# A change to a kernel

A Trainium2 kernel in raw Bass. Each change is traced through the code before it is run; then its result is given, and at the end why.

## The inputs

From the reference program:

~~~python
D_MODEL = 1024
BATCH = 1
SEQ = 512
DEPTH = 1
MEM_LEN = 256
HEAD_DIM = 64
ATTN_WIDTH = D_MODEL // 2
N_Q_HEADS = ATTN_WIDTH // HEAD_DIM
N_KV_HEADS = N_Q_HEADS // 4
Q_PER_KV = N_Q_HEADS // N_KV_HEADS
WINDOW = 128
BLOCK = 128
CONV_CH = D_MODEL // 4
CONV_WIDTH = 31
MEM_WIDTH = D_MODEL // 4
N_MEM_HEADS = MEM_WIDTH // HEAD_DIM
MIX_WIDTH = ATTN_WIDTH + CONV_CH + MEM_WIDTH
ROPE_THETA = 500000.0
ROPE_DIM = HEAD_DIM // 4
D_FF = 256 * math.ceil(8 * D_MODEL / 3 / 256)
EPS = 1e-6
Q_COLS = N_Q_HEADS * HEAD_DIM
KV_COLS = N_KV_HEADS * HEAD_DIM
GLU_COLS = 2 * CONV_CH
MQ_COLS = N_MEM_HEADS * HEAD_DIM
IN_COLS = Q_COLS + 2 * KV_COLS + GLU_COLS + MQ_COLS
SPLITS = [Q_COLS, Q_COLS + KV_COLS, Q_COLS + 2 * KV_COLS, Q_COLS + 2 * KV_COLS + GLU_COLS]
DEPTH_2 = 2
N_MIXERS = 2
N_HEADS = 16
N_KV_HEADS_2 = 4
GROUP = N_HEADS // N_KV_HEADS_2
IDX_HEADS = 8
IDX_DIM = 64
TOPK_MAX = 256
Q_BLOCK = 128
ROPE_THETA_2 = 10000.0
CONV_WIDTH_2 = 3
NORM_EPS = 1e-6
def setup_inputs(seed=0):
    out = dict(first_inputs(seed))
    for name, value in second_inputs(seed + 1).items():
        if name != "x":
            out[name + "_2"] = value
    return out
def setup_inputs(seed=0):
    import zlib
    import numpy as np
    out = dict(_drawn_inputs(seed))
    spreads = {}
    factors = {'g_q': 7.972,
     'g_k': 7.877,
     'sinks': 64.0,
     'b_dw': 3.859,
     'g_conv_ln': 2.918,
     'b_conv_ln': 8.0,
     'g_mem': 8.0,
     'g_mq': 8.0,
     'g_mk': 8.0,
     'norm1_g_2': 4.602,
     'norm2_g_2': 7.299,
     'attn_q_norm_g_2': 8.0,
     'attn_k_norm_g_2': 8.0,
     'idx_k_ln_g_2': 8.0,
     'idx_k_ln_b_2': 8.0}
    for name, (base, spread) in spreads.items():
        noise = np.random.default_rng([zlib.crc32(name.encode()), seed]).standard_normal(out[name].shape)
        drawn = base * np.exp(spread * noise) if base else spread * noise
        out[name] = __import__('jax').numpy.asarray(drawn.astype(out[name].dtype))
    for name, factor in factors.items():
        out[name] = (out[name] * factor).astype(out[name].dtype)
    return out
~~~

## The kernel

This version passes the check below. Parts that the changes do not touch are left out, as marked.

~~~python
from contextlib import ExitStack
import math
import numpy as np
import concourse.bass as bass
from concourse import mybir
ALU = mybir.AluOpType
ACT = mybir.ActivationFunctionType
F32 = mybir.dt.float32
F32R = mybir.dt.float32r
BF16 = mybir.dt.bfloat16
I32 = mybir.dt.int32
AX_X = mybir.AxisListType.X
P = 128
T = 512
D = 1024
KC = D // P
# ... lines 17 to 19 left out
TT = T // P
# ... lines 21 to 23 left out
RING = 4
LEAD = 3
WT = KC * P
DOWN_CUTS = (0, 6, 12, 17, 22)
UP_JOBS = 2 * FC
DOWN_JOBS = 4 * KC
# ... lines 30 to 49 stand in the diff
PAD_A = CONV_A - 1
PAD_B = CONV_B - 1
# ... lines 52 to 60 left out
PI_B = float(np.float32(np.round((TWO_PI - PI_A) * 2 ** 21) / 2 ** 21))
PI_C = float(np.float32(TWO_PI - PI_A - PI_B))
# ... lines 63 to 66 left out
for _name, _n in (("g_ffn1", KC), ("g_mix", KC), ("g_ffn2", KC), ("n1_0", KC), ("n2_0", KC), ("n1_1", KC),
                  ("n2_1", KC), ("g_mem", KC), ("g_q", 1), ("g_k", 1), ("g_mq", 1), ("g_mk", 1), ("g_q2", 1),
                  ("g_k2", 1), ("ln_g", 1), ("ln_b", 1), ("b_dw", 2), ("cln_g", 2), ("cln_b", 2), ("w_dw", 2 * CONV_A),
                  ("sinks", 8), ("conv_w", KC * CONV_B), ("ada_b", 2 * 6 * KC), ("freq_a", 1), ("freq_b", 1), ("sign_a", 1), ("sign_b", 1)):
# ... lines 71 to 80 left out
    def at(self, key):
        assert self.keys[self.given] == key, (key, self.keys[self.given])
        self.given += 1
        return self.sem
def build(nc, A, out):
    ctx = ExitStack()
    with ctx:
# ... lines 88 to 136 left out
        ones = keep("ones", P)
        cols = keep("cols", NCOLS)
        modc = keep("modc", 2 * 6 * KC)
# ... lines 140 to 155 left out
        c_over = over[:, :, KC - 1, :]
        c_apart = ada_raw[:, 2 * T:4 * T].rearrange("p (s t) -> p s t", s=2)
        c_room = nc.dram_tensor("c_room", (P, 2 * T), F32).ap().rearrange("p (s t) -> p s t", s=2)
        ada_tile = (ada_raw[:, 0:2 * T].rearrange("p (s t) -> p s t", s=2), over[:, :, KC - 2, :], over[:, :, KC - 3, :])
        tab_one, tab_two, tab_sin, tab_cos = (ada_raw[:, n * T:(n + 1) * T] for n in range(4))
        def bank(n):
            return ps[:, n * T:(n + 1) * T]
        def chunk(t, k, width=T):
            return t[:, k * width:(k + 1) * width]
        def col(name, n=0, count=1):
            at = COLS[name][0] + n
            return cols[:, at:at + count]
# ... lines 168 to 174 left out
        TILES_A = ["g0", "a0", "kA", "g1", "a1", "vA", "qA0", "qA1", "qA2", "qA3", "mq0", "mq1",
                   "mk0", "mk1", "mv0", "mv1"]
        TILES_B = ["ki", "wi", "qi0", "qi1", "qi2", "qi3", "vB0", "vB1", "kB0", "kB1"] + [f"qB{t}" for t in range(8)]
        first_job, at = {}, 0
        for stage, count in (("ffn0", UP_JOBS + DOWN_JOBS), ("mixA", len(TILES_A)), ("outA", KC),
                             ("ffn1", UP_JOBS + DOWN_JOBS), ("mixB", len(TILES_B)), ("outB", KC),
                             ("ffn2", UP_JOBS + DOWN_JOBS), ("mixC", 3 * KC), ("outC", KC),
                             ("ffn3", UP_JOBS + DOWN_JOBS)):
# ... lines 183 to 217 left out
        ada_done = sem("ada_done")
# ... lines 219 to 243 left out
        RAW = {n: first_job[stage] for n, stage in enumerate(("ffn0", "mixA", "ffn1", "mixB", "ffn2", "mixC", "ffn3"))}
        RAW_PAIRS = {n: 2 if n == 0 else 1 for n in RAW}
# ... lines 246 to 253 stand in the diff
            same = [q for q in range(r) if ADA_SLOTS[q] == ADA_SLOTS[r]]
            return same[-1] if same else None
        def raw_halves(n):
            return (raw2_hi, raw2_lo) if n == 4 else (h_hi, h_lo)
        def shift_of(n):
            return modc[:, 3 * (n - 3) * KC:(3 * (n - 3) + 1) * KC]
        def shift_sum(n, s):
            return tmp[:, 3 * T + s * P:3 * T + s * P + (8 if n == 3 and s == 1 else P)]
# ... lines 262 to 271 left out
        HEADS = [t for t in TILES_A + TILES_B if has_norm(t) or has_rope(t)]
# ... lines 273 to 275 left out
        def step_of_rope(t):
            if t == "ki":
                return 6
            at = (TILES_A if t in TILES_A else TILES_B).index(t)
            return at + 4 if t[0] == "k" else at + 2
# ... lines 281 to 287 stand in the diff
        sq_read = Marks(sem("sq_read"), SQUARES)
        h_scaled = Marks(sem("h_scaled"), SCALED)
# ... lines 290 to 297 left out
        h_roped = Marks(sem("h_roped"), ROPES)
# ... lines 299 to 323 left out
        evac = Marks(sem("evac"), [t for t in TILES_A + TILES_B if is_token_major(t) or t == "ki" or t[0] == "g"])
# ... lines 325 to 406 left out
        TOP_EARLY = sum(before + between for before, between in TOPS_AT.values())
        TAPS_AT = {2: 3, 3: 3, 4: 6, 5: 6, 6: 5, 7: 6, 8: 3, 9: 5, 10: 5, 11: 4, 12: 3}
        LATE_TAPS = 2 * CONV_A - sum(TAPS_AT.values())
# ... lines 410 to 416 left out
        TAB = ["ang", "turns", "whole", "r1p", "r1", "r2p", "r2", "r3p", "r3", "clamp"]
        d_conv = Marks(sem("d_conv"), [(t, c) for c in range(2) for t in range(CONV_A)])
# ... lines 419 to 426 stand in the diff
                        ("tabB", "sin"), ("tabB", "abs"), ("tabB", "cos"), "stdB"])
        shift_acc = Marks(sem("shift_acc"), [(n, q, k) for n in SHIFTED for q in range(2) for k in range(KC)])
        g_misc = Marks(sem("g_misc"), [("tabA", s) for s in ["pos"] + TAB] + ["mem_sq", "mem_sum4", "mem_sum2", "mem_sum"] +
                       [("tabB", s) for s in ["pos"] + TAB])
        p_misc = Marks(sem("p_misc"), ["mem_total", "mem_spread", "conv_total", "conv_var", "conv_spread", "shift3", "ki_total", "shift4", "shift5", "shift6"])
# ... lines 432 to 446 left out
        def after(eng, marks, key):
            eng.wait_ge(marks.sem, marks.value[key])
# ... lines 449 to 469 left out
        def half_of(n, name):
            slot = {"A11": 0, "A12": 0, "S3": 1, "S2": 2, "S4": 2, "S1": 3, "A22": 3}[name]
            at = ((first_job[f"ffn{n}"] + slot) % RING) * WT
            return at + (HW if name in ("A12", "S4", "A22") else 0)
        def raw_half(n, u, which):
            slot = (unit_job(n, u) + which // 2) % RING
# ... lines 476 to 511 left out
        def _(sp):
            def load(first, i, step, src):
                slot, width = first % RING, src.shape[-1]
                sp.wait_ge(w_lo_done, i * step + (first + 1))
                sp.dma_start(w_raw[:, slot * WT:slot * WT + width], src).then_inc(w_in[slot], 16)
# ... lines 517 to 550 left out
            def swap_halves(t):
# ... lines 552 to 564 left out
                for head in range(0, P, HD):
                    for to, of in ((head, head + half), (head + half, head)):
                        sp.dma_start(turned(t)[to:to + half, :], straight(t)[of:of + half, :]).then_inc(rot_sem(t)[0], 16)
# ... lines 568 to 593 left out
        def _(pool):
            def c_again(stage):
                pool.wait_ge(c_stored, 16)
                pool.wait_ge(ada_done, ADA_FIRST[stage])
                pool.dma_start(c_row(stage), c_room).then_inc(c_in, 16)
            def ada_load(r):
                slot = ADA_SLOTS[r]
                if ada_before(r) is not None:
                    pool.wait_ge(ada_done, ada_before(r) + 1)
                pool.dma_start(ada_tile[slot], A["ada_w"][r].rearrange("p (s t) -> p s t", s=2)).then_inc(ada_in[slot], 16)
            def ada_rows(n):
                stage = f"ffn{n}"
                pool.wait_ge(job_done, first_job[stage] + UP_JOBS + RING)
                if n == 0:
                    pool.dma_start(c_over, A["c_row"].rearrange("p (s t) -> p s t", s=2)).then_inc(c_in, 16)
                else:
                    c_again(stage)
                placed = False
                for r in range(ADA_FIRST[stage], ADA_FIRST[stage] + ADA_COUNT[stage]):
# ... lines 613 to 615 left out
                            after(pool, a_misc, (("tabA", "tabB")[n], "cos"))
                    ada_load(r)
# ... lines 618 to 628 stand in the diff
                pool.wait_ge(w_hi_done, first + 1)
                pool.wait_ge(w_lo_done, first + RING)
                for half in range(2):
                    at = slot * WT + half * WT // 2
# ... lines 633 to 635 left out
            def tables(which, positions, freq, turn):
                pool.wait_ge(hid_done, (turn - 1) * FC + 12)
                if turn == 2:
                    after(pool, h_roped, "qA3")
                    pool.wait_ge(ada_done, ADA_FIRST["ffn1"])
# ... lines 641 to 652 left out
                pool.tensor_scalar(tab_two, tab_one, 1.0 / TWO_PI, ROUNDER, ALU.mult, ALU.add).then_inc(did("turns"), 1)
# ... lines 654 to 662 left out
            tables("tabA", "positions", col("freq_a"), 1)
            ada_rows(0)
            for j in range(LEAD):
# ... lines 666 to 671 left out
            def halve_memory(part, done, before):
                after(pool, g_misc, before)
# ... lines 674 to 683 stand in the diff
                    pool.tensor_tensor(qA[:, :], memx[:, :], memx[:, :], ALU.mult).then_inc(g_misc.at("mem_sq"), 1)
                    halve_memory(4, "mem_sum4", "mem_sq")
# ... lines 686 to 688 left out
                if j == 11:
                    after(pool, a_misc, "mem_hi")
# ... lines 691 to 698 stand in the diff
                        after(pool, g_kept, group)
                        to, _ = group_places(True, group)
                        high, _ = group_places(False, group)
                        kept = kept_turned(group).rearrange("p (k t) -> p k t", k=2)
                        pool.tensor_tensor(to, kept, f32(high), ALU.subtract).then_inc(g_low.at(group), 1)
            after(pool, h_roped, "qA3")
            tables("tabB", "positions_2", col("freq_b"), 2)
            ada_rows(1)
            for j in range(LEAD):
                split(first_job["mixB"] + j)
            pool.wait_ge(x_done, 32)
# ... lines 710 to 720 stand in the diff
                    after(pool, i_sum, (1, 5))
                if j == 11:
                    after(pool, i_sum, (2, 1))
# ... lines 724 to 734 stand in the diff
                for n, ((s_hi, s_lo), (m_hi, m_lo)) in enumerate(pairs):
                    if ready:
# ... lines 737 to 739 left out
                    mm = pe.matmul(dest, s_lo, m_hi, start=False, stop=last and n == len(pairs) - 1)
# ... lines 741 to 748 left out
            def norm_total(n):
                pe.wait_ge(ss_done, (KC + 1) * (n + 1))
                for b in range(TT):
                    mm = pe.matmul(bank(6)[:, b:b + 1], ssum[:, b * P:(b + 1) * P], ones[:, 0:1], start=True, stop=True)
                mm.then_inc(total_done, 1)
            def idle(count):
                for _ in range(count):
                    pe.matmul(bank(7)[:, 0:P], ones[:, :], ones[:, :], start=True, stop=True)
            def norm_spread(n):
                if n == 0:
                    pe.wait_ge(identity_in, 16)
                pe.wait_ge(rstd_done, n + 1)
                for b in range(TT):
# ... lines 762 to 776 stand in the diff
                    for k in range(KC):
                        pe.wait_ge(raw_lo_done, n * KC + k + 1)
# ... lines 779 to 784 left out
                        if k < KC - 1 and last:
                            mm.then_inc(raw_read, 1)
                        if (pair, k) == TOTAL_AT.get(n):
# ... lines 788 to 793 stand in the diff
                hid_hi, hid_lo, _, t_hi, t_lo, _, _ = places(n)
                def up(i, first=False, normed_first=None):
# ... lines 796 to 813 left out
                def half_product(dest, name, moving_of, first, last):
# ... lines 815 to 1017 left out
            def pair_score(pair, q_of, k_of, ident, mask):
# ... lines 1019 to 1021 left out
                to = scores_of(pair, n)
# ... lines 1023 to 1047 left out
            def pair_values(pair, pT, width, values_of):
# ... lines 1049 to 1054 left out
                for half in range(2):
                    at = (2 * (X % 2) + half) * width
                    slot = 2 * (X % 2) + half
# ... lines 1058 to 1080 left out
            def betweenA(m, part):
# ... lines 1082 to 1087 left out
                if part == 0 and m == 6:
# ... lines 1089 to 1092 left out
                    mm.then_inc(p_misc.at("mem_total"), 1)
                if part == 1 and m == 7:
# ... lines 1095 to 1099 left out
                    mm.then_inc(p_misc.at("mem_spread"), 1)
# ... lines 1101 to 1103 left out
            def sumsA(u):
                if u == LATE_TAPS + 2:
# ... lines 1106 to 1108 left out
                    mm.then_inc(p_misc.at("conv_total"), 1)
                if u == LATE_TAPS + 9:
# ... lines 1111 to 1113 left out
                    mm.then_inc(p_misc.at("conv_var"), 1)
                if u == len(PAIRS_A) + 2:
# ... lines 1116 to 1121 left out
                    mm.then_inc(p_misc.at("conv_spread"), 1)
# ... lines 1123 to 1171 left out
            def betweenB(m, part):
# ... lines 1173 to 1176 left out
                if part == 0 and m == 3:
                    after(pe, evac, "ki")
                    pe.matmul(bank(6), matsB[:, P:2 * P], kraw[:, :], start=True, stop=True)\
                        .then_inc(p_misc.at("ki_total"), 1)
# ... lines 1181 to 1234 left out
        def _(act):
            def split(first, i, step, width=WT):
                slot = first % RING
                cut = slice(slot * WT, slot * WT + width)
                act.wait_ge(w_in[slot], i * (16 * step // RING) + 16 * (first // RING + 1))
# ... lines 1240 to 1283 left out
            def ffn(n, shift, next_gain=None):
# ... lines 1285 to 1346 left out
                def second_high_of(u, i, which):
                    act.wait_ge(w_sum_done, i * 8 + (4 * nth_unit(n, u) + W_SUM[("S4", "S1")[which]]))
                    act.wait_ge(job_done, i * 4 + (unit_job(n, u - 1) + 1 + which + RING))
                    at, slot = half_of(n, ("S2", "S1")[which]), (unit_job(n, u) + which) % RING
                    act.activation(w_hi[:, at:at + WT], w_raw[:, slot * WT:(slot + 1) * WT], ACT.Copy).then_inc(w_hi_done, 1)
# ... lines 1352 to 1388 left out
                def early_down(s):
                    job, m = J + UP_JOBS + s, nth_unit(n, FC - 1)
                    slot = job % RING
                    act.wait_ge(w_in[slot], 16 * (job // RING + 1))
# ... lines 1393 to 1420 left out
                def down(i, last, by_parts=False, first=False, ends=False):
                    for s in range(8):
# ... lines 1423 to 1426 left out
                        if first and s == 3 and n == 0:
                            act.wait_ge(c_in, 16)
                            act.activation(c_over, c_over, ACT.Silu).then_inc(c_ready, 1)
# ... lines 1430 to 1499 left out
            def query_std(which, count):
                mine = [QUERIES[which == "B"].index(t) for t in TURNED_SQUARES if t[1] == which]
                first, last = 2 * TT * mine[0], 2 * TT * (mine[-1] + 1)
# ... lines 1503 to 1533 left out
            def group_high(group):
                after(act, o_turned, group)
                to, of = group_places(False, group)
                act.activation(to, of, ACT.Copy).then_inc(g_hi.at(group), 1)
# ... lines 1538 to 1556 left out
            act.activation(sink8[:, :], col("sinks", 0, 8), ACT.Copy).then_inc(a_misc.at("sink8"), 1)
# ... lines 1558 to 1684 left out
            attention(PAIRS_B, pB, T, pTB, qscB, lambda u: None)
            after(act, d_misc, "geff1")
            project("outB", 4, geff[:, KC:2 * KC])
            ffn(2, modc[:, 3 * KC:4 * KC], geff[:, 2 * KC:3 * KC])
            norm(5, modc[:, 6 * KC:7 * KC])
            J = first_job["mixC"]
            for i in range(2):
                for q in range(12):
# ... lines 1693 to 1695 left out
                    if (i, q) == (0, 0):
                        after(act, d_misc, "c_scaled")
# ... lines 1698 to 1700 left out
                        act.wait_ge(z_done, i * 4 + (l + 1))
                        act.activation(chunk(c_sb, l % 2), bank(q % 4), ACT.Copy).then_inc(c_done, 1)
# ... lines 1703 to 1708 stand in the diff
        @block.vector
        def _(dve):
            def split(first, i=0, step=4, width=WT):
                slot = first % RING
                cut = slice(slot * WT, slot * WT + width)
                dve.wait_ge(w_hi_done, i * step + (first + 1))
                dve.tensor_tensor(w_lo[:, cut], w_raw[:, cut], f32(w_hi[:, cut]), ALU.subtract).then_inc(w_lo_done, 1)
            def lead(first, i=0, step=4):
                if first + LEAD < JOBS or step > 4:
                    split(first + LEAD, i, step)
            def sum_x(r, j, parity):
                dve.wait_ge(sq_done, j + (8 * r + 1))
                dve.wait_ge(ss_done, j + ((KC + 1) * r + 1))
                dve.tensor_tensor(ssum[:, :], ssum[:, :], chunk(tmp, parity), ALU.add).then_inc(ss_done, 1)
# ... lines 1723 to 1726 left out
            def update_x(r, j, b, gates, job, i, step):
                dve.wait_ge(job_done, i * step + (job + 1 + RING))
                here = x[:, bass.ds(j * T, T)]
                dve.scalar_tensor_tensor(here, bank(b), gates[:, bass.ds(j, 1)], here, ALU.mult, ALU.add)\
# ... lines 1731 to 1736 left out
            def shift_through(n, q):
                job, acc = RAW[n] + q, shift_sum(n, q)
                width, at = acc.shape[-1], (job % RING) * WT
                dve.wait_ge(w_hi_done, job + 1)
                for k in range(KC):
                    w = w_raw[:, at + k * width:at + (k + 1) * width]
                    if k == 0:
                        dve.tensor_scalar(acc, w, shift_of(n)[:, 0:1], None, ALU.mult).then_inc(shift_acc.at((n, q, k)), 1)
                    else:
                        after(dve, shift_acc, (n, q, k - 1))
                        dve.scalar_tensor_tensor(acc, w, shift_of(n)[:, k:k + 1], acc, ALU.mult, ALU.add)\
                            .then_inc(shift_acc.at((n, q, k)), 1)
            def norm(n, gain, shift):
# ... lines 1750 to 1767 left out
                for k in range(KC + 1):
# ... lines 1769 to 1777 left out
                    if k:
                        dve.wait_ge(h_hi_done, KC * n + k)
                        dve.scalar_tensor_tensor(chunk(h_lo, k - 1), fresh(n, k - 1, ring), shift[:, k - 1:k],
                                                 f32(chunk(h_hi, k - 1)), ALU.add, ALU.subtract)\
# ... lines 1782 to 1785 left out
                if n in SHIFTED:
                    after(dve, p_misc, f"shift{n}")
                    for s in range(2):
                        width = shift_sum(n, s).shape[-1]
                        copied = dve.tensor_copy(shift_out(n, s)[0:width, :],
                                                 bank(7)[0:width, 8 + 2 * (n - 3) + s:9 + 2 * (n - 3) + s])
                    copied.then_inc(d_misc.at(f"shift{n}"), 1)
                if n % 2 == 0 and n // 2 in SEVEN:
                    dve.tensor_tensor(shift_gap[:, :], shift[:, 0:KC // 2], shift[:, KC // 2:KC], ALU.subtract)\
# ... lines 1795 to 1801 stand in the diff
                at = ADA_FIRST[stage] + r
                slot = ADA_SLOTS[at]
                dve.wait_ge(ada_in[slot], 16 * (ada_used(at) + 1))
                if stage == "ffn0":
# ... lines 1806 to 1813 stand in the diff
                hid_hi, hid_lo, hid_whole, t_hi, t_lo, t_sum, h_whole = places(n)
                def hidden_low(i, u):
# ... lines 1816 to 1819 left out
                def up(i, first=False):
                    for s in range(4):
# ... lines 1822 to 1835 left out
                        elif raw:
# ... lines 1837 to 1844 left out
                            else:
                                after(dve, d_misc, f"shift{2 * n}")
                                dve.scalar_tensor_tensor(chunk(tmp, 2 + u), chunk(tmp, 2 + u), shift_out(2 * n, 1),
                                                         chunk(tmp, u), ALU.add, ALU.mult).then_inc(hid_done, 1)
# ... lines 1849 to 1856 left out
                def t_sums(k):
# ... lines 1858 to 1863 left out
                    dve.scalar_tensor_tensor(t_room(t_sum, k, 2), near[:, high], shift_gap[:, k:k + 1], far[:, high],
                                             ALU.add, ALU.subtract).then_inc(t_sum_done, 1)
                    dve.wait_ge(t_sum_done, first + 1)
                    dve.scalar_tensor_tensor(t_room(t_sum, k, 1), far[:, high], up_shift, t_room(t_sum, k, 0),
                                             ALU.add, ALU.subtract).then_inc(t_sum_done, 1)
                    dve.wait_ge(t_sum_done, first + 3)
                    dve.scalar_tensor_tensor(t_room(t_sum, k, 3), far[:, low], up_shift, t_room(t_sum, k, 1),
                                             ALU.add, ALU.subtract).then_inc(t_sum_done, 1)
# ... lines 1872 to 1875 left out
                def third_sum(u, i):
# ... lines 1877 to 1880 left out
                    dve.tensor_tensor(sum_room(n), raw_half(n, u, 0), raw_half(n, u, 2), ALU.add).then_inc(w_sum_done, 1)
                def first_sum(u, i):
                    dve.wait_ge(w_sum_done, i * 8 + (4 * nth_unit(n, u) + W_SUM["S3"]))
                    dve.tensor_tensor(raw_half(n, u, 2), raw_half(n, u, 2), raw_half(n, u, 3), ALU.add).then_inc(w_sum_done, 1)
                def second_sum(u, i):
                    dve.wait_ge(first_lo_done, i * 2 + (nth_unit(n, u) + 1))
                    dve.wait_ge(w_sum_done, i * 8 + (4 * nth_unit(n, u) + W_SUM["S1"]))
                    dve.tensor_tensor(raw_half(n, u, 0), raw_half(n, u, 0), raw_half(n, u, 2), ALU.add).then_inc(w_sum_done, 1)
                def fourth_sum(u, i):
                    dve.wait_ge(w_sum_done, i * 8 + (4 * nth_unit(n, u) + W_SUM["S2"]))
                    dve.tensor_tensor(raw_half(n, u, 1), raw_half(n, u, 1), raw_half(n, u, 0), ALU.add).then_inc(w_sum_done, 1)
                def first_low_of(u, i):
                    at, slot = half_of(n, "A11"), unit_job(n, u) % RING
# ... lines 1894 to 1901 left out
                def second_low_of(u, i, which):
                    at, slot = half_of(n, ("S2", "S1")[which]), (unit_job(n, u) + which) % RING
# ... lines 1904 to 1913 left out
                def raw_both():
# ... lines 1915 to 1918 left out
                    else:
                        after(dve, d_misc, f"shift{2 * n}")
                        dve.scalar_tensor_tensor(chunk(hid_whole, 0), chunk(tmp, 2), shift_out(2 * n, 1), chunk(tmp, 0),
                                                 ALU.add, ALU.mult).then_inc(hid_done, 1)
# ... lines 1923 to 1929 left out
                def unit(i, e, last=False):
# ... lines 1931 to 1945 left out
                    dve.tensor_tensor(unit_bank(u, "e"), kept_part(u, "S3"), kept_part(u, "S1"), ALU.add).then_inc(up_sum_done, 1)
# ... lines 1947 to 1952 left out
                    dve.tensor_tensor(both, both, gate_banks(u), ALU.add).then_inc(gate_sum_done, 1)
# ... lines 1954 to 1964 left out
                def units():
# ... lines 1966 to 1995 left out
                    unit(UNITS // 2 - 1, 1, last=True)
                def down(i, last, by_parts=False, rows=(0,) * 8):
                    for s in range(8):
                        for r in range(sum(rows[:s]), sum(rows[:s + 1])):
                            ada_row(f"ffn{n}", sum(map(sum, ADA_AT[f"ffn{n}"][:i])) + r)
                        if last and s == 6:
                            if n == 0:
                                gains(0, "n1_0", 1)
# ... lines 2004 to 2014 stand in the diff
                                whole_low(u)
                        if by_parts and s >= 6:
# ... lines 2017 to 2020 left out
                        if s % 4 == 3 and not by_parts:
                            t = s // 4
                            update_x(2 * n + 1, i * 2 + t, 4 + t, gates, J + UP_JOBS + s, i, 8)
                            if n < 3:
# ... lines 2025 to 2031 stand in the diff
                else:
                    up(0, True)
# ... lines 2034 to 2039 left out
                if n < 3:
                    clear_sum(2 * n + 1)
                    for i in range(KC // 2):
                        down(i, i == KC // 2 - 1, by_parts=i == 0 and n in SEVEN, rows=ADA_AT[f"ffn{n}"][i])
# ... lines 2044 to 2048 left out
            def project(stage, r, gates, next_gain):
                J = first_job[stage]
                clear_sum(r)
                for i in range(KC // 4):
                    for s in range(4):
                        if stage == "outC" or i * 4 + s + LEAD >= KC:
                            if i * 4 + s + LEAD == KC:
                                dve.wait_ge(w_lo_done, J + KC + RING)
                            if r >= 4 and i * 4 + s + LEAD in (KC, KC + 1):
# ... lines 2058 to 2071 stand in the diff
                lead(J + 3, KC // 4 - 1)
            def ones_beside(v, count):
# ... lines 2074 to 2081 left out
            def head_norm(t, dest):
                W = M if t[:2] == "mk" else T
                after(dve, h_spread, t)
                if t == "ki":
                    dve.scalar_tensor_tensor(dest, dest, col("ln_g"), bank(5), ALU.mult, ALU.mult)\
                        .then_inc(d_misc.at("ki_g"), 1)
                    after(dve, d_misc, "ki_g")
                    dve.tensor_scalar(dest, dest, col("ln_b"), None, ALU.add).then_inc(h_normed.at(t), 1)
# ... lines 2090 to 2092 left out
            def head_rope(t, rop, dest):
# ... lines 2094 to 2100 left out
                dve.tensor_tensor(dest, chunk(rop, 0), chunk(rop, 1), ALU.add).then_inc(h_roped.at(t), 1)
# ... lines 2102 to 2110 left out
            def pair_max(pair, qns):
                n, q = keys_of(pair), query_column(pair)
                top_, shift = small2(0, pair), small2(1, pair)
# ... lines 2114 to 2124 left out
                if pair[0] != "win":
                    dve.tensor_tensor(shift, top_, qns[:, q:q + 2], ALU.mult).then_inc(u_negmax.at(pair), 1)
# ... lines 2127 to 2132 left out
                dve.scalar_tensor_tensor(shift, sink, -1.0, top_, ALU.mult, ALU.min).then_inc(u_negmax.at(pair), 1)
# ... lines 2134 to 2136 left out
            def keep_turned(pair, pT, width):
                X = PAIRS.index(pair)
# ... lines 2139 to 2159 left out
            def group_low(group):
                after(dve, g_hi, group)
                to, of = group_places(True, group)
                high, _ = group_places(False, group)
                dve.tensor_tensor(to, of, f32(high), ALU.subtract).then_inc(g_lo.at(group), 1)
# ... lines 2165 to 2173 left out
            dve.memset(ones[:, :], 1.0).then_inc(job_done, RING)
# ... lines 2175 to 2205 left out
            def conv_tap(t, c):
                src = glu[:, c * (PAD_A + T) + t:c * (PAD_A + T) + t + T]
                w = col("w_dw", c * CONV_A + t)
                if t == 0:
                    after(dve, glu_done, f"a{c}")
                    dve.tensor_scalar(bank(2 + c), src, w, col("b_dw", c), ALU.mult, ALU.add).then_inc(d_conv.at((t, c)), 1)
                else:
                    after(dve, d_conv, (t - 1, c))
                    dve.scalar_tensor_tensor(chunk(conv, c) if t >= LEAVES_BANK[c] else bank(2 + c), src, w,
                                             chunk(conv, c) if t > LEAVES_BANK[c] else bank(2 + c),
                                             ALU.mult, ALU.add).then_inc(d_conv.at((t, c)), 1)
# ... lines 2217 to 2259 left out
            def conv_part(u):
                if 1 <= u <= LATE_TAPS:
                    conv_tap(CONV_A - LATE_TAPS - 1 + u, 1)
                if u in (LATE_TAPS + 4, LATE_TAPS + 5):
                    after(dve, p_misc, "conv_total")
                    for c in [u - LATE_TAPS - 4]:
                        dve.scalar_tensor_tensor(chunk(conv, c), bank(5), -1.0 / (2 * P), chunk(conv, c), ALU.mult,
                                                 ALU.add).then_inc(d_misc.at(f"ctr{c}"), 1)
                if u == LATE_TAPS + 7:
                    after(dve, a_misc, "conv_sq1")
                    dve.tensor_tensor(chunk(hsA, 0), chunk(hsA, 0), chunk(hsA, 1), ALU.add).then_inc(d_misc.at("conv_sqs"), 1)
                if u == 26:
                    after(dve, a_misc, "conv_std")
                    dve.reciprocal(hrA[:, 64 + 32:64 + 32 + TT], hrA[:, 32:32 + TT]).then_inc(d_misc.at("conv_rstd"), 1)
# ... lines 2274 to 2290 left out
            dve.tensor_tensor(kraw[:, :], bank(0), ssum[:, :], ALU.mult).then_inc(d_misc.at("ki_scaled"), 1)
            dve.tensor_tensor(relu[0:8, 0:T], bank(1)[0:8, :], ssum[0:8, :], ALU.mult).then_inc(d_misc.at("wi_scaled"), 1)
            def index_sum(b, h):
# ... lines 2294 to 2301 left out
                else:
                    after(dve, i_sum, (b, h - 1))
                    dve.scalar_tensor_tensor(s, r, w, s, ALU.mult, ALU.add).then_inc(i_sum.at((b, h)), 1)
# ... lines 2305 to 2320 left out
            ones_beside(vB, 4 * TT).then_inc(d_misc.at("onesB"), 1)
            narrow("B", matsB, ident16B, mask16B)
            done = 0
            for m in range(2, len(TILES_B) + 1):
                if m == 2:
                    after(dve, p_misc, "ki_total")
                    dve.scalar_tensor_tensor(kraw[:, :], bank(6), -1.0 / HD, kraw[:, :], ALU.mult, ALU.add)\
                        .then_inc(d_misc.at("ki_ctr"), 1)
# ... lines 2329 to 2347 left out
            def topB(u):
                if u == 1:
                    head_rope("qB7", ropB, chunk(qB, 7))
                at = TOP_EARLY + sum(n for v, n in TOPS_IN_PAIRS.items() if v < u)
                for b, r in ROUND_LIST[at:at + TOPS_IN_PAIRS.get(u, 0)]:
                    take_top(b, r)
            query_inverse("B", 8 * len(QUERIES[1]), qscB, qnsB)
            attention(PAIRS_B, qnsB, pTB, T, osbB, topB)
            after(dve, d_misc, "geff1")
            project("outB", 4, modc[:, 2 * KC:3 * KC], geff[:, KC:2 * KC])
            ffn(2, geff[:, KC:2 * KC], modc[:, 3 * KC:4 * KC], modc[:, 5 * KC:6 * KC], geff[:, 2 * KC:3 * KC])
            norm(5, geff[:, 2 * KC:3 * KC], modc[:, 6 * KC:7 * KC])
            for l in range(2):
                dve.memset(zc[:, l * (PAD_B + T):l * (PAD_B + T) + PAD_B], 0.0)
            J = first_job["mixC"]
            for i in range(2):
# ... lines 2364 to 2369 stand in the diff
                        dve.tensor_tensor(zc[:, PAD_B:PAD_B + T], bank(1), ssum[:, :], ALU.mult)\
                            .then_inc(d_misc.at("z_scaled"), 1)
# ... lines 2372 to 2374 left out
                    if role == 1:
# ... lines 2376 to 2379 left out
                        if (i, q) == (0, 1):
                            after(dve, d_misc, "z_scaled")
                            dve.scalar_tensor_tensor(z, z, shift_out(5, 1), chunk(c_sb, 0), ALU.add, ALU.mult).then_inc(z_done, 1)
# ... lines 2383 to 2385 left out
                        for t in range(CONV_B):
# ... lines 2387 to 2391 left out
                            else:
                                dve.wait_ge(tap_done, i * 12 + (3 * l + t + 4))
                                dve.scalar_tensor_tensor(y, z, w, y, ALU.mult, ALU.add).then_inc(tap_done, 1)
# ... lines 2395 to 2431 left out
def layout(v):
# ... lines 2433 to 2461 left out
    q, k, vv, u, mq = np.split(w, [512, 640, 768, 1280], axis=1)
# ... lines 2463 to 2465 left out
    w = np.concatenate([ug[:, :P], ua[:, :P], k, ug[:, P:], ua[:, P:], vv, q, mq, g["w_mem_kv"][0]], axis=1)
    a["w_mix"] = tiles(w)
    w = g["w_out"][0]
    a["w_out"] = tiles(np.concatenate([heads_apart(w[:512], 0, order), w[512:]], axis=0))
    w = g["attn_w_in_2"][0]
    q, k, vv, qi, ki, wi = np.split(w, [1024, 1280, 1536, 2048, 2112], axis=1)
    order = [h for pair in range(2) for r in range(4) for h in (8 * pair + r, 8 * pair + 4 + r)]
    q = heads_apart(q, 1, order)
    main = tiles(np.concatenate([ki, ki, qi, vv, k, q], axis=1))
    wt = np.zeros((1, P, WT), np.float32)
    wt[:, :, :KC * 8] = tiles(wi, 8)
    a["w_mix_b"] = np.concatenate([main[0:1], wt, main[1:]], axis=0)
    a["w_out_b"] = tiles(heads_apart(g["attn_w_out_2"][0], 0, order))
    b_gate, c_gate, uu = (tiles(t) for t in np.split(g["conv_w_in_2"][0], 3, axis=1))
# ... lines 2480 to 2486 stand in the diff
    import concourse.bacc as bacc
    from concourse.bass_utils import run_bass_kernel_spmd
    arrays = layout(inputs)
    nc = bacc.Bacc("TRN2", target_bir_lowering=False, num_devices=1)
    aps = {n: nc.dram_tensor(f"in_{n}", a.shape, mybir.dt.from_np(a.dtype), kind="ExternalInput").ap()
# ... lines 2492 to 2496 left out
    return np.ascontiguousarray(got.reshape(D, T).T).reshape(1, T, D)
~~~

## The check

Each version is built for the chip and then run in the instruction-level simulator with its race detector on. The run must end, and the outputs must be finite and agree with the reference within bounds. A version can fail by a data race, a semaphore race, a deadlock, NaN or inf, wrong values, a read of memory that it has not written, or a refusal by the build. The simulator fills memory that was never written with NaN and refuses most reads of bytes that still belong to an earlier tile.

## Change 1, to the kernel above

~~~diff
--- before.py
+++ after.py
@@ -30,20 +30,20 @@
 ADA_ROWS = 2 * 6 * KC
 ADA_AT = {
     "ffn0": ((0, 0, 0, 0, 1, 1, 1, 1), (1, 2, 1, 1, 2, 1, 2, 1), (1, 2, 1, 1, 2, 1, 2, 1), (1, 1, 1, 1, 0, 0, 0, 0)),
-    "outA": ((1, 1, 1, 1, 1, 1, 1, 1),),
-    "ffn1": ((0, 0, 0, 0, 1, 1, 1, 1), (1, 1, 1, 1, 1, 1, 1, 1), (1, 1, 1, 1, 1, 1, 1, 1), (1, 1, 0, 0, 0, 0, 0, 0)),
-    "outB": ((1, 1, 1, 1, 1, 0, 0, 0),),
+    "ffn1": ((0, 0, 0, 0, 1, 1, 1, 1), (1, 1, 1, 1, 1, 2, 1, 1), (1, 1, 1, 1, 1, 2, 1, 1), (1, 1, 0, 0, 0, 0, 0, 0)),
     "ffn2": ((0, 0, 0, 0, 1, 1, 1, 1), (1, 2, 1, 1, 1, 2, 1, 1), (1, 2, 1, 1, 1, 2, 1, 1), (1, 1, 0, 0, 0, 0, 0, 0)),
-    "outC": ((1, 1, 1, 1, 1, 0, 0, 0),),
+    "mixC": ((1, 0, 1) * 5 + (1, 1, 1, 1, 0, 1, 1, 0, 0),),
 }
 ADA_STAGES = list(ADA_AT)
 ADA_COUNT = {stage: sum(map(sum, at)) for stage, at in ADA_AT.items()}
 ADA_FIRST = {stage: sum(ADA_COUNT[t] for t in ADA_STAGES[:n]) for n, stage in enumerate(ADA_STAGES)}
 def ada_slots(stage):
-    if stage[:3] == "out":
+    if stage == "mixC":
         return (0,) * ADA_COUNT[stage]
     late = sum(ADA_AT[stage][3])
     return ((1, 2, 0) * 32)[:ADA_COUNT[stage] - late] + (1, 0, 1, 0)[:late]
+ADA_GROUPS = (0, 1, 4, 7, 2, 3, 5, 6, 8, 10, 9, 11)
+ADA_ORDER = [g * KC + k for g in ADA_GROUPS for k in range(KC)]
 ADA_SLOTS = sum((ada_slots(stage) for stage in ADA_STAGES), ())
 CONV_A = 31
 CONV_B = 3
@@ -246,8 +246,9 @@
         TOTAL_AT = {n: (0, 1) if n else (0, KC - 2) for n in RAW}
         SPREAD_AT = {n: (0, 2) if n else (1, 0) for n in RAW}
         SHIFTED = range(3, 7)
+        LEADS = (2,)
         def c_row(stage):
-            return c_apart if stage[:3] == "out" else c_over
+            return c_apart if stage == "mixC" else c_over
         def ada_used(r):
             return ADA_SLOTS[:r].count(ADA_SLOTS[r])
         def ada_before(r):
@@ -281,7 +282,6 @@
         def ropes_at(tiles, m):
             due = [t for t in tiles if has_rope(t) and step_of_rope(t) == m]
             return sorted(due, key=lambda t: t[0] != "k")
-        ROPES_A = [t for m in range(len(TILES_A) + 4) for t in ropes_at(TILES_A, m)]
         ROPES = [t for tiles in (TILES_A, TILES_B) for m in range(len(tiles) + 4) for t in ropes_at(tiles, m)]
         RINGED = [t for t in HEADS if has_rope(t) and t[0] == "q"]
         h_sq = Marks(sem("h_sq"), SQUARES)
@@ -419,8 +419,8 @@
         d_misc = Marks(sem("d_misc"),
                        ["geff0", "g0_scaled", "a0_scaled", "onesA", "ident16A", "mask16A", "mem_rstd"] +
                        [("mem", k) for k in range(KC)] +
-                       ["qinvA", "qscA", "qnsA", "ctr0", "ctr1", "conv_sqs", "conv_rstd", "conv_n0", "conv_n1", "geff1", "shift3", "ki_scaled", "wi_scaled", "onesB", "ident16B", "mask16B", "ki_ctr", "ki_g",
-                        "qinvB", "qscB", "qnsB", "geff2", "shift4", "geff3", "shift5", "c_scaled", "z_scaled", "shift6"])
+                       ["qinvA", "qscA", "qnsA", "ctr0", "ctr1", "conv_sqs", "conv_rstd", "conv_n0", "conv_n1", "geff1", "geff2", "shift3", "ki_scaled", "wi_scaled", "onesB", "ident16B", "mask16B", "ki_ctr", "ki_g",
+                        "qinvB", "qscB", "qnsB", "shift4", "geff3", "shift5", "c_scaled", "z_scaled", "shift6"])
         a_misc = Marks(sem("a_misc"),
                        ["sink8", ("tabA", "sin"), ("tabA", "abs"), ("tabA", "cos"), "mem_std", "mem_hi", "stdA",
                         "conv_sq0", "conv_sq1", "conv_std", "conv_y0", "conv_y1",
@@ -618,11 +618,6 @@
                     if n == 0 and r == 2:
                         pool.wait_ge(c_ready, 1)
                         pool.dma_start(c_room, c_over).then_inc(c_stored, 16)
-            def ada_beside(stage, tile):
-                if tile == 0:
-                    c_again(stage)
-                if tile < ADA_COUNT[stage]:
-                    ada_load(ADA_FIRST[stage] + tile)
             pool.wait_ge(raw_lo_done, KC)
             def split(first):
                 slot = first % RING
@@ -674,10 +669,6 @@
                 pool.tensor_tensor(qA[:, 0:part * M], qA[:, 0:part * M], qA[:, part * M:2 * part * M], ALU.add)\
                     .then_inc(g_misc.at(done), 1)
             for j in range(LEAD, len(TILES_A) + KC):
-                if j == len(TILES_A):
-                    after(pool, h_roped, ROPES_A[-1])
-                if j - len(TILES_A) - LEAD + 1 >= 0:
-                    ada_beside("outA", j - len(TILES_A) - LEAD + 1)
                 split(first_job["mixA"] + j)
                 if j == 5:
                     pool.wait_ge(stage_in, 32)
@@ -691,8 +682,6 @@
                     for k in range(4):
                         low = pool.tensor_tensor(chunk(mh_lo, k), chunk(memx, k), f32(chunk(mh_hi, k)), ALU.subtract)
                     low.then_inc(mem_low, 1)
-            for tile in range(KC - LEAD + 1, KC):
-                ada_beside("outA", tile)
             def turned_lows():
                 for group in GROUPS:
                     if low_by_pool(group):
@@ -710,11 +699,7 @@
             pool.dma_start(matsB[:, :], A["mats"]).then_inc(stage_in, 16)
             for j in range(LEAD, len(TILES_B) + KC):
                 if j == len(TILES_B) + LEAD:
-                    after(pool, h_roped, "qB7")
-                    ada_beside("outB", 0)
                     turned_lows()
-                if j - len(TILES_B) - LEAD + 1 > 0:
-                    ada_beside("outB", j - len(TILES_B) - LEAD + 1)
                 if j == 9:
                     after(pool, h_roped, "qi3")
                 if j == 10:
@@ -724,11 +709,11 @@
                 if 15 <= j <= 20:
                     after(pool, h_roped, f"qB{j - 15}")
                 split(first_job["mixB"] + j)
-            for tile in range(KC - LEAD + 1, KC):
-                ada_beside("outB", tile)
+            after(pool, h_roped, "qB7")
             ada_rows(2)
-            for tile in range(KC):
-                ada_beside("outC", tile)
+            c_again("mixC")
+            for r in range(ADA_COUNT["mixC"]):
+                ada_load(ADA_FIRST["mixC"] + r)
         @block.tensor
         def _(pe):
             def product(ready, dest, pairs, first, last):
@@ -762,15 +747,15 @@
                     mm = pe.matmul(bank(6)[:, b * P:(b + 1) * P], token_rstd[:, b:b + 1].to_broadcast([P, P]), identity[:, :],
                                    start=True, stop=True)
                 mm.then_inc(spread_done, 1)
+            def shift_total(n):
+                after(pe, shift_acc, (n, 1, KC - 1))
+                for s in range(2):
+                    acc = shift_sum(n, s)
+                    mm = pe.matmul(bank(7)[0:acc.shape[-1], 8 + 2 * (n - 3) + s:9 + 2 * (n - 3) + s], acc, ones[:, 0:1],
+                                   start=True, stop=True)
+                mm.then_inc(p_misc.at(f"shift{n}"), 1)
             def first_two(js, n, pairs=1):
                 hi, lo = raw_halves(n)
-                if n in SHIFTED:
-                    after(pe, shift_acc, (n, 1, KC - 1))
-                    for s in range(2):
-                        acc = shift_sum(n, s)
-                        mm = pe.matmul(bank(7)[0:acc.shape[-1], 8 + 2 * (n - 3) + s:9 + 2 * (n - 3) + s], acc, ones[:, 0:1],
-                                       start=True, stop=True)
-                    mm.then_inc(p_misc.at(f"shift{n}"), 1)
                 for pair in range(pairs):
                     last = pair == pairs - 1
                     take(js + 2 * pair + 1)
@@ -788,6 +773,8 @@
                             norm_total(n)
                         if (pair, k) == SPREAD_AT.get(n):
                             norm_spread(n)
+                        if n in SHIFTED and (pair, k) == (0, KC - 2):
+                            shift_total(n)
             def ffn(n):
                 J = first_job[f"ffn{n}"]
                 N = 2 * n
@@ -1703,6 +1690,7 @@
                     if role == 2:
                         act.wait_ge(y_done, i * 4 + (l + 3))
                         act.activation(y_hi[:, bass.ds(i * (4 * T) + l * T, T)], chunk(tap, l % 2), ACT.Copy).then_inc(y_hi_done, 1)
+            act.wait_ge(ada_done, ADA_ROWS)
             after(act, d_misc, "geff3")
             project("outC", 6, geff[:, 3 * KC:4 * KC])
             ffn(3, modc[:, 9 * KC:10 * KC])
@@ -1795,7 +1783,7 @@
                         .then_inc(shift_gap_done, 1)
                     dve.wait_ge(shift_gap_done, SEVEN.index(n // 2) + 1)
             def gains(n, g, scale_at):
-                dve.wait_ge(ada_done, (scale_at + 1) * KC)
+                dve.wait_ge(ada_done, (ADA_GROUPS.index(scale_at) + 1) * KC)
                 dve.scalar_tensor_tensor(geff[:, n * KC:(n + 1) * KC], modc[:, scale_at * KC:(scale_at + 1) * KC], 1.0,
                                          col(g, 0, KC), ALU.add, ALU.mult).then_inc(d_misc.at(f"geff{n}"), 1)
             def ada_row(stage, r):
@@ -1806,8 +1794,9 @@
                     dve.wait_ge(c_ready, 1)
                 else:
                     dve.wait_ge(c_in, 16 * (ADA_STAGES.index(stage) + 1))
-                dve.tensor_tensor_reduce(ada_tile[slot], ada_tile[slot], c_row(stage), 1.0, col("ada_b", at), ALU.mult, ALU.add,
-                                         modc[:, at:at + 1]).then_inc(ada_done, 1)
+                to = ADA_ORDER[at]
+                dve.tensor_tensor_reduce(ada_tile[slot], ada_tile[slot], c_row(stage), 1.0, col("ada_b", to), ALU.mult, ALU.add,
+                                         modc[:, to:to + 1]).then_inc(ada_done, 1)
             def ffn(n, gain, shift, gates, next_gain=None):
                 norm(2 * n, gain, shift)
                 J = first_job[f"ffn{n}"]
@@ -2004,11 +1993,12 @@
                                 dve.wait_ge(c_stored, 16)
                             elif n == 1:
                                 gains(1, "n2_0", 4)
+                                gains(2, "n1_1", 7)
                             elif n == 2:
                                 gains(3, "n2_1", 10)
                         if last and n in (1, 2) and 8 - LEAD <= s < 10 - LEAD:
                             shift_through(2 * n + 1, s - (8 - LEAD))
-                        if not (last and (n != 2 and s >= 8 - LEAD or s == 7)):
+                        if not (last and (n not in LEADS and s >= 8 - LEAD or s == 7)):
                             split(J + UP_JOBS + s + LEAD, i, 8, down_width(s, by_parts, last))
                         if by_parts and s < 4:
                             for u in range(6 + 4 * s, 10 + 4 * s):
@@ -2025,7 +2015,7 @@
                                 sum_x(2 * n + 1, i * 2 + t, t)
                             if next_gain is not None:
                                 raw_low(2 * n + 1, i * 2 + t, next_gain)
-                        if last and n == 2 and s == 7:
+                        if last and n in LEADS and s == 7:
                             split(J + UP_JOBS + s + LEAD, i, 8)
                 if n in SEVEN:
                     units()
@@ -2058,14 +2048,10 @@
                                 shift_through(r, i * 4 + s + LEAD - KC)
                             if i * 4 + s < KC - 1:
                                 lead(J + s, i)
-                        for q in range(ADA_AT[stage][0][i * 4 + s]):
-                            ada_row(stage, sum(ADA_AT[stage][0][:i * 4 + s]) + q)
-                        if stage == "outB" and i * 4 + s == 6:
-                            gains(2, "n1_1", 7)
                         if stage == "outB" and i * 4 + s == 0:
-                            dve.wait_ge(ada_done, 3 * KC)
+                            dve.wait_ge(ada_done, 5 * KC)
                         if stage == "outC" and i * 4 + s == 0:
-                            dve.wait_ge(ada_done, 9 * KC)
+                            dve.wait_ge(ada_done, ADA_ROWS)
                         update_x(r, i * 4 + s, s, gates, J + s, i, 4)
                         sum_x(r, i * 4 + s, s % 2)
                         raw_low(r, i * 4 + s, next_gain)
@@ -2364,6 +2350,9 @@
                 for q in range(12):
                     if i or q:
                         lead(J + q, i, 12)
+                    tile = 12 * i + q
+                    for r in range(sum(ADA_AT["mixC"][0][:tile]), sum(ADA_AT["mixC"][0][:tile + 1])):
+                        ada_row("mixC", r)
                     if (i, q) == (0, 0):
                         dve.wait_ge(job_done, J + 2 + RING)
                         dve.tensor_tensor(chunk(c_sb, 0), bank(0), ssum[:, :], ALU.mult).then_inc(d_misc.at("c_scaled"), 1)
@@ -2480,7 +2469,7 @@
     a["w_mix_c"] = np.ascontiguousarray(np.stack([c_gate, uu, b_gate], axis=1)).reshape(3 * KC, P, WT)
     a["w_out_c"] = tiles(g["conv_w_out_2"][0])
     ada = [np.asarray(g["ada_w_2"][l]).T for l in range(2)]
-    a["ada_w"] = np.ascontiguousarray(np.concatenate(ada, axis=0)).reshape(ADA_ROWS, P, D)
+    a["ada_w"] = np.ascontiguousarray(np.concatenate(ada, axis=0).reshape(ADA_ROWS, P, D)[ADA_ORDER])
     a["c_row"] = np.ascontiguousarray(np.broadcast_to(g["c_2"].reshape(1, D), (P, D)))
     return a
 def kernel(**inputs):
~~~

### Trace

1. The hunks, in order.
 a. ADA tables: stages outA, outB and outC go. ffn1 grows, mixC is new, and ADA_GROUPS/ADA_ORDER permute the rows.
 b. LEADS = (2,). c_row uses c_apart for mixC only.
 c. ROPES_A goes.
 d. d_misc: "geff2" moves to just after "geff1".
 e. Pool: ada_beside goes, with the waits on ROPES_A[-1] and qB7 around it. qB7 is now awaited before ada_rows(2), followed by the mixC loads.
 f. PE: shift_total moves from before the first_two loop to (pair, k) = (0, KC-2). It touches bank 7 and tmp chunk 3.
 g. ACT: a new wait for ada_done at ADA_ROWS before outC.
 h. DVE: gains thresholds, permuted destinations, an earlier gains(2), rows inside mixC, and new outB/outC waits.
 i. Host: ada_w is permuted.

2. Counts. ffn0 has 4+11+11+4 = 30 rows, ffn1 4+9+9+2 = 24, ffn2 4+10+10+2 = 26. mixC has 5*2+6 = 16 over 15+9 = 24 tiles, which matches `tile = 12 * i + q`. The total is 96 = ADA_ROWS. Firsts are 0, 30, 54, 80.

3. Permutation. ADA_GROUPS puts modc group 0 at rows 0-7, 1 at 8-15, 4 at 16-23, 7 at 24-31, 2 at 32-39, 3 at 40-47, 5 at 48-55, 6 at 56-63, 8 at 64-71, 10 at 72-79, 9 at 80-87 and 11 at 88-95. Each of 0..11 appears once. The host reorders with `[ADA_ORDER]`, row `at` is loaded as `A["ada_w"][r]`, and both `col("ada_b", to)` and `modc[:, to:to + 1]` use the original column. Weights, bias and destination agree.

4. Is every gain computed after its rows?
 - gains(0) uses group 1 and waits 16, within ffn0's 30.
 - gains(1) uses group 4 and waits 24. gains(2) uses group 7 and waits 32. Both run in ffn1 at last, s == 6, where 54 rows have been issued.
 - gains(3) uses group 10, index 9, and waits 80. ffn2 ends at exactly 80, with its last rows at i=3, s=0 and s=1, before s == 6.
 No DVE wait needs a row that the same queue issues later. The Marks order geff1, geff2, shift3 matches the calls.

5. Shifts and gates on DVE.
 - Gate 2 in outB waits 40, which covers rows 32-39.
 - shift_through(4) reads group 3, rows 40-47, which no explicit threshold covers. Is that read ordered? In ffn1 the slots are (1,2,0) repeated for 22 rows, then (1,0). Row 52 takes slot 1, last used by row 51, so Pool waits for ada_done 52 before the load, and DVE waits on that load's ada_in. Rows through 51 are therefore ordered before later DVE work.
 - Gate 5 ends at rows 54 and 55, in ffn2 at i=0, s=4 and s=5. Columns j=6 and j=7 are read at i=3. Row 53 is covered because c_again("ffn2") waits 54 and DVE waits c_in 48.
 - Group 6 finishes at row 63, inside ffn2, before shift_through(5) at last, s=5. Later rows' ada_in waits cover it the same way.
 - Groups 8, 9 and 11 are covered by the outC wait for 96.

6. ACT readers. Group 3 is read in ffn(2), after geff1, whose increment follows row 53's issue and the ordered rows 40-47. Group 6 is read in norm(5). It used to be finished by ffn1 and now is finished in ffn2. ACT's h_hi line is left out, but DVE's h_lo subtracts h_hi from fresh, and the printed shift use points to ACT consuming DVE's fresh value, which comes after gains(3)'s wait for 80. Group 9 in ffn(3) is ordered by the new ACT wait for 96. All 96 rows are issued by DVE within mixC, so that wait cannot block its own producer.

7. Pool and c_row. c_in reaches 16, 32, 48 and 64 from ffn0, ffn1, ffn2 and mixC, and DVE waits 16*(index+1) = 32, 48, 64. Each c_again first waits for ada_done to reach ADA_FIRST, so an old c is fully read, and two DMAs of that semaphore never overlap across a wait. mixC's c_apart overwrites tab_sin/tab_cos columns 2T..4T; `after(pool, h_roped, "qB7")` precedes it in Pool's queue. tables turn 2 still waits h_roped "qA3" and ada_done 30, which ends ffn0's use of slot 0. The last A rope is qA3 (step 9+2 = 11, against 6 for kA), so the lost ROPES_A wait is repeated there.

8. turned_lows loses the qB7 wait in front of it. It still waits g_kept for each group, which follows attention output. DVE ropes qB7 at topB(1). The exact g_kept increment is left out.

9. mixC rows. All use slot 0, and each load waits for the previous row's ada_done. Tile 0 needs one row; Pool loads it after ffn2's rows with no wait on mixC work. Is ada_raw free in mixC? Before the change, the outC loads followed ada_rows(2) directly and sat there throughout mixC, so columns 0..4T were already occupied by ADA data then. The queue shows no cycle: DVE waits Pool's DMA, and Pool waits DVE's earlier row.

10. shift_total. RAW_PAIRS is 1 for n in 3..6, so (0, 6) is met exactly once. It waits for shift_acc(n, 1, 7), done in the earlier down or project stage, so no deadlock. The p_misc order still has shift3 before ki_total. Bank 7 columns 8..15 are written with start=True. By the Trainium skill's PSUM page this clears accumulate bits for the bank. Could the first-two products accumulate there? A full-width product in bank 7 would have overwritten the earlier version's result, so they do not use it.

11. The move also delays PE's read of tmp[:, 3T..]. Formerly it preceded norm_spread, so spread_done implied the read was over. Now spread is at k=2 and the read at k=6, while DVE's norm may be writing `fresh(n, k, ring)`. Does fresh reach tmp chunk 3? The definition of fresh and ring is left out. Printed writers of chunk 3 after these sums, such as the next `shift_through`, follow norm, which waits p_misc shift{n}. The squares use chunks 0 and 1. No printed line shows a collision.

12. LEADS = (2,) equals the old n == 2 tests; the splits are unchanged.

13. Weighing. Counts, permutation, thresholds and semaphore totals all close. The riskiest new access is the later shift_total read of tmp chunk 3. Among printed writers it is closed by `after(dve, p_misc, f"shift{n}")` at the end of norm, with the ring unseen. If it failed, it would be a data race. The forecast is a pass.

Verdict before the run: it passes the check (chance of passing: 66 in 100).

### Result

The version passed the check. It also gave the right result on a Trainium2 chip.

## Why change 1 passed

A near version deadlocked:

~~~text
DeadlockException: Deadlock detected!
simulate(): machine quiescent with 41 timeline(s) still parked — deadlock:
  core 0 I-10393: parked on SemWait { wait: SyncWait { sync_type: semaphore, id: 142, ant_name: Some("ada_done"), wait_mode: sem_ge_imm, wait_value: Some(96), wait_reg: None }, receive_overhead_ns: 4 }
  core 0 I-14063: parked on SemWait { wait: SyncWait { sync_type: semaphore, id: 114, ant_name: Some("w_hi_done"), wait_mode: sem_ge_imm, wait_value: Some(306), wait_reg: None }, receive_overhead_ns: 7 }
[cut]
~~~

From that version to this one:

~~~diff
--- before.py
+++ after.py
@@ -33,5 +33,5 @@
     "ffn1": ((0, 0, 0, 0, 1, 1, 1, 1), (1, 1, 1, 1, 1, 2, 1, 1), (1, 1, 1, 1, 1, 2, 1, 1), (1, 1, 0, 0, 0, 0, 0, 0)),
     "ffn2": ((0, 0, 0, 0, 1, 1, 1, 1), (1, 2, 1, 1, 1, 2, 1, 1), (1, 2, 1, 1, 1, 2, 1, 1), (1, 1, 0, 0, 0, 0, 0, 0)),
-    "mixC": ((1, 0, 1) * 5 + (1, 0, 1, 1, 0, 1, 1, 0, 0),),
+    "mixC": ((1, 0, 1) * 5 + (1, 1, 1, 1, 0, 1, 1, 0, 0),),
 }
 ADA_STAGES = list(ADA_AT)
~~~

The place where it could most easily have broken is a count. ACT and DVE both hold back `outC` until `ada_done` reaches `ADA_ROWS`, which is 2 * 6 * 8 = 96. The increments come one per issued `ada_row`, and their number follows from the `ADA_AT` tuples alone. `ffn0` gives 30, `ffn1` 24 and `ffn2` 26. `mixC` gives 10 from `(1, 0, 1) * 5` and 6 from `(1, 1, 1, 1, 0, 1, 1, 0, 0)`, so the total is exactly 96.

The near version has `(1, 0, 1, 1, 0, 1, 1, 0, 0)`, which is 5. `mixC` then issues 15 rows and `ada_done` stops at 95. Its message shows a timeline parked on `ada_done` at 96, a value that no remaining instruction can bring. The `w_hi_done` wait for 306 is likely the follower: DVE waiting for a weight half that ACT would make only after `act.wait_ge(ada_done, ADA_ROWS)`. The message does not name the engines.

The rule comes from the code and the message: a wait for a fixed total needs issued increments that add up to at least that total. The trailing row also carries the last column of group 11, so lowering the wait to 95 in the near version would end the wait but leave that column unwritten (inferred from the code, not run).

The trace in hindsight. The forecast was right. Step 2 decided it: 30 + 24 + 26 + 16 recounts to 96, and the near version's 95 shows how little slack there was. 

Steps 3, 4, 5 and 7 recount: thresholds 16, 24, 32 and 80, the `outB` wait of 40, and `c_in` waits of 32, 48 and 64.

Steps 6, 8, 10 and 11 rested partly on left-out lines: ACT's `h_hi` in `norm`, the increment of `g_kept`, the other users of bank 7, and the definition of `fresh`. The pass settles them for the simulator, and the chip run gave right values. Step 10 did not mention `idle`, which writes `bank(7)[:, 0:P]` over the same columns; its calls are left out.

To carry over. When a change moves work between stages by editing count tables, add up every table and compare the total of issued increments with each fixed value that a wait names.
